# A change to a kernel

A Trainium2 kernel in Tile for eight cores. Each change is traced through the code before it is run; then its result is given, and at the end why.

## The inputs

From the reference program:

~~~python
D_MODEL = 1024
BATCH = 1
SEQ = 512
DEPTH = 2
DEC_BATCH = 1
DEC_SEQ = 1024
PAST_LEN = 128
N_HEADS = 8
N_KV_HEADS = 2
HEAD_DIM = 64
ATT_WIDTH = N_HEADS * HEAD_DIM
KV_WIDTH = N_KV_HEADS * HEAD_DIM
WINDOW = 128
BLOCK = 128
ROPE_DIM = HEAD_DIM // 4
ROPE_THETA = 500000.0
F_GROUPS = 4
F_GROUP_DIM = 128
F_WIDTH = F_GROUPS * F_GROUP_DIM
PLE_DIM = 256
EPS = 1e-6
SPLITS = [ATT_WIDTH, KV_WIDTH, KV_WIDTH, ATT_WIDTH, F_WIDTH, F_WIDTH, D_MODEL, D_MODEL]
IN_WIDTH = sum(SPLITS)
SPLIT_IDX = list(np.cumsum(SPLITS)[:-1])
kernel_name = "hybrid_window_gqa_fnet_gated_encoder"
_drawn_inputs = setup_float32
def setup_float32(seed: int = 0) -> dict:
    key = jax.random.key(0)
    ks = jax.random.split(key, 16)
    f32 = jnp.float32
    nrm = lambda k, shape, scale: jax.random.normal(k, shape, f32) * scale
    return {
        "x_prompt": nrm(ks[0], (BATCH, SEQ, D_MODEL), 1.0),
        "x_sample": nrm(ks[1], (DEC_BATCH, DEC_SEQ, D_MODEL), 1.0),
        "p_prompt": nrm(ks[2], (DEPTH, BATCH, SEQ, PLE_DIM), 1.0),
        "p_sample": nrm(ks[3], (DEPTH, DEC_BATCH, DEC_SEQ, PLE_DIM), 1.0),
        "ln1": 1.0 + nrm(ks[4], (DEPTH, D_MODEL), 0.01),
        "w_in": nrm(ks[5], (DEPTH, D_MODEL, IN_WIDTH), D_MODEL ** -0.5),
        "sink": nrm(ks[6], (DEPTH, N_HEADS), 0.5),
        "w_fmix": nrm(ks[7], (DEPTH, F_GROUPS, F_GROUP_DIM, F_GROUP_DIM), F_GROUP_DIM ** -0.5),
        "w_ao": nrm(ks[8], (DEPTH, ATT_WIDTH, D_MODEL), ATT_WIDTH ** -0.5),
        "w_fo": nrm(ks[9], (DEPTH, F_WIDTH, D_MODEL), F_WIDTH ** -0.5),
        "w_out": nrm(ks[10], (DEPTH, D_MODEL, D_MODEL), 0.5 * D_MODEL ** -0.5),
        "w_pe": nrm(ks[11], (DEPTH, PLE_DIM, D_MODEL), 0.5 * PLE_DIM ** -0.5),
        "ln_pg": 1.0 + nrm(ks[12], (DEPTH, D_MODEL), 0.01),
        "w_pg": nrm(ks[13], (DEPTH, D_MODEL, D_MODEL), D_MODEL ** -0.5),
        "ln_f": 1.0 + nrm(ks[14], (D_MODEL,), 0.01),
    }
def setup_float32(seed=0):
    import zlib
    import numpy as np
    out = dict(_drawn_inputs(seed))
    spreads = {}
    factors = {'ln1': 8.0, 'sink': 8.0, 'ln_pg': 8.0, 'ln_f': 5.745}
    for name, (base, spread) in spreads.items():
        noise = np.random.default_rng([zlib.crc32(name.encode()), seed]).standard_normal(out[name].shape)
        drawn = base * np.exp(spread * noise) if base else spread * noise
        out[name] = __import__('jax').numpy.asarray(drawn.astype(out[name].dtype))
    for name, factor in factors.items():
        out[name] = (out[name] * factor).astype(out[name].dtype)
    return out
def setup_inputs():
    return {k: jnp.asarray(v).astype(jnp.bfloat16) for k, v in setup_float32(0).items()}
~~~

## The kernel

This version passes the check below.

~~~python
import contextlib
import ml_dtypes
import numpy as np
import concourse.bass as bass
from concourse import mybir
F32 = mybir.dt.float32
F16 = mybir.dt.float16
BF = mybir.dt.bfloat16
I32 = mybir.dt.int32
ALU = mybir.AluOpType
ACT = mybir.ActivationFunctionType
NC_ = 8
P = 128
D = 1024
KC = 8
TS, TP = 128, 64
T = TS + TP
W = 1344
GROUP = [list(range(8))]
EPS = 1e-6
def input_shard_spec():
    tok = ("core_a", "core_b", "hbm")
    return {
        "x_prompt": (None, tok, None),
        "x_sample": (None, tok, None),
        "p_prompt": (None, None, tok, None),
        "p_sample": (None, None, tok, None),
    }
def _tables():
    core = np.arange(8)
    inv = 500000.0 ** (-np.arange(0, 16, 2) / 16.0)
    rope = np.zeros((8, P, 2, T))
    rope[:, :, 0, :] = 1.0
    for c in core:
        pos = np.concatenate([TS * c + np.arange(TS), TP * c + np.arange(TP)])
        ang = pos[None, :] * inv[:, None]
        for base in (0, 64):
            rope[c, base : base + 8, 0] = np.cos(ang)
            rope[c, base + 8 : base + 16, 0] = np.cos(ang)
            rope[c, base : base + 8, 1] = -np.sin(ang)
            rope[c, base + 8 : base + 16, 1] = np.sin(ang)
    mask = np.zeros((8, P, 704))
    q = np.arange(P)[:, None]
    k = np.arange(384)[None, :]
    qp = (np.arange(P) % 64)[:, None]
    kp = np.arange(320)[None, :]
    for c in core:
        j = TS * (c - 1) + k
        ok = (np.abs(k - TS - q) <= 128) & (j >= 0) & (j < 1024)
        mask[c, :, :384] = np.where(ok, 0.0, -1e30)
        j = TP * (c - 2) + kp
        ok = (np.abs(kp - 128 - qp) <= 128) & (j >= 0) & (j < 512)
        mask[c, :, 384:] = np.where(ok, 0.0, -1e30)
    fs = np.zeros((8, P, 4, 2, 128))
    fp = np.zeros((8, P, 4, 2, 64))
    b = np.arange(P)[:, None]
    bp = (np.arange(P) % 64)[:, None]
    for c in core:
        for jj in range(4):
            for par in range(2):
                t = TS * c + 2 * np.arange(64)[None, :] + par
                th = 2 * np.pi * (((128 * jj + b) * t) % 1024) / 1024
                fs[c, :, jj, par, :64] = np.cos(th) / np.sqrt(1024)
                fs[c, :, jj, par, 64:] = np.sin(th) / np.sqrt(1024)
                t = TP * c + 2 * np.arange(32)[None, :] + par
                th = 2 * np.pi * (((64 * jj + bp) * t) % 512) / 512
                fp[c, :, jj, par, :32] = np.cos(th) / np.sqrt(512)
                fp[c, :, jj, par, 32:] = np.sin(th) / np.sqrt(512)
    four = np.concatenate([fs.reshape(8, P, 1024), fp.reshape(8, P, 512)], axis=2)
    a = np.arange(P)
    th = 2 * np.pi * ((a[:, None] * a[None, :]) % 128) / 128
    chan = np.concatenate([np.cos(th), -np.sin(th)], axis=1) / np.sqrt(128)
    four = np.concatenate([four, np.broadcast_to(chan[None], (8, P, 256))], axis=2)
    return (
        rope.reshape(8, P, 2 * T).astype(np.float32),
        mask.astype(ml_dtypes.bfloat16),
        four.astype(np.float16),
        np.eye(P).astype(ml_dtypes.bfloat16),
    )
def kernel(tc, ins, outs):
    nc = tc.nc
    rope_d, mask_d, four_d, eye_d = (
        nc.inline_tensor(a, name=n) for a, n in zip(_tables(), ("c_rope", "c_mask", "c_four", "c_eye"))
    )
    pid = nc.partition_id()
    PARTS = ((0, TS, TS), (TS, T, TP))
    with contextlib.ExitStack() as st:
        const = st.enter_context(tc.tile_pool(name="const", bufs=1))
        wpool = st.enter_context(tc.tile_pool(name="wts", bufs=9))
        big = st.enter_context(tc.tile_pool(name="big", bufs=1))
        work = st.enter_context(tc.tile_pool(name="work", bufs=2))
        psum = st.enter_context(tc.tile_pool(name="psum", bufs=8, space=bass.MemoryType.PSUM))
        def ps(name="ps"):
            return psum.tile([P, 512], F32, tag="ps", name=name)
        stage = big.tile([P, 6144], BF, name="stage", tag="sd")
        xs = stage[:, 0:1024]
        xp = stage[0:TP, 1024:2048]
        psm = stage[:, 2048:2560].rearrange("p (l c) -> p l c", l=2)
        ppr = stage[0:TP, 2560:3072].rearrange("p (l c) -> p l c", l=2)
        wmix = stage[:, 3072:4096].rearrange("p (l g d) -> p l g d", l=2, g=4)
        nc.sync.dma_start(out=xs, in_=ins["x_sample"][0])
        eyeb = const.tile([P, P], BF, name="eyeb")
        nc.scalar.dma_start(out=eyeb[:], in_=eye_d[:, :])
        nc.sync.dma_start(out=xp, in_=ins["x_prompt"][0])
        gl = const.tile([32, P], BF, name="gl")
        nc.scalar.dma_start(out=gl[0:16, :], in_=ins["ln1"].rearrange("l (c p) -> (l c) p", p=P))
        nc.sync.dma_start(out=gl[16:32, :], in_=ins["ln_pg"].rearrange("l (c p) -> (l c) p", p=P))
        glf = const.tile([KC, P], BF, name="glf")
        half = const.tile([P, 1], F32, name="half")
        nc.gpsimd.memset(half[:], -0.5)
        warm = const.tile([P, 1], F32, name="warm")
        nc.scalar.activation(out=warm[:], in_=half[:], func=ACT.Exp)
        def wslab(src, kc, cols):
            t = wpool.tile([P, 4096], BF, tag="w", name="w")
            v = t[:, : kc * cols].rearrange("p (k c) -> p k c", k=kc)
            nc.sync.dma_start(out=v, in_=src.rearrange("(k p) c -> p k c", p=P))
            return v
        rope = const.tile([P, 2, T], F32, name="rope")
        mask = const.tile([P, 704], BF, name="mask")
        four = const.tile([P, 1792], F16, name="four")
        four_s = four[:, 0:1024].rearrange("p (j r c) -> p j r c", j=4, r=2)
        four_p = four[:, 1024:1536].rearrange("p (j r c) -> p j r c", j=4, r=2)
        chan = four[:, 1536:1792].rearrange("p (a t) -> p a t", a=2)
        sink_b = const.tile([P, 2, 2, 4], BF, name="sink_b")
        def tables_a():
            nc.sync.dma_start(out=rope[:].rearrange("p a t -> p (a t)"), in_=rope_d[bass.ds(pid, 1)].rearrange("a p f -> (a p) f"))
        def tables_b():
            nc.sync.dma_start(out=mask[:], in_=mask_d[bass.ds(pid, 1)].rearrange("a p f -> (a p) f"))
            nc.sync.dma_start(
                out=sink_b[:].rearrange("p l b i -> p (l b i)"),
                in_=ins["sink"].rearrange("l h -> (l h)").rearrange("(a d) -> a d", a=1).partition_broadcast(P).rearrange("p a h -> p (a h)"),
            )
            nc.sync.dma_start(out=four[:], in_=four_d[bass.ds(pid, 1)].rearrange("a p f -> (a p) f"))
            nc.sync.dma_start(out=wmix.rearrange("p l g d -> p (l g) d"), in_=ins["w_fmix"].rearrange("l g c d -> c (l g) d"))
            nc.sync.dma_start(out=psm, in_=ins["p_sample"][:, 0].rearrange("l t c -> t l c"))
            nc.sync.dma_start(out=ppr, in_=ins["p_prompt"][:, 0].rearrange("l t c -> t l c"))
            nc.sync.dma_start(out=glf[:], in_=ins["ln_f"].rearrange("(c p) -> c p", p=P))
        def load_first(l):
            wi = ins["w_in"][l]
            w = {}
            w["kv"] = wslab(wi[:, 512:768], 8, 256)
            w["u"] = wslab(wi[:, 1280:1792], 8, 512)
            if l == 0:
                tables_a()
            w["q"] = wslab(wi[:, 0:512], 8, 512)
            w["ga"] = wslab(wi[:, 768:1280], 8, 512)
            w["gf"] = wslab(wi[:, 1792:2304], 8, 512)
            w["mga"] = [wslab(wi[:, 2304:2816], 8, 512)]
            return w
        def load_rest(l, w, gate):
            wi = ins["w_in"][l]
            t = wpool.tile([P, 4096], BF, tag="w", name="w")
            nc.scalar.copy(out=t[0:1, 0:1], in_=gate)
            v = t[:].rearrange("p (k c) -> p k c", k=8)
            nc.sync.dma_start(out=v, in_=wi[:, 2816:3328].rearrange("(k p) c -> p k c", p=P))
            w["mga"].append(v)
            if l == 0:
                tables_b()
            w["mgf"] = [wslab(wi[:, 3328 + 512 * i : 3840 + 512 * i], 8, 512) for i in range(2)]
            w["fo"] = wslab(ins["w_fo"][l], 4, 1024)
            t = wpool.tile([P, 4096], BF, tag="w", name="w")
            w["ao"] = t[:].rearrange("p (k c) -> p k c", k=4)
            for b in range(2):
                nc.sync.dma_start(
                    out=w["ao"][64 * b : 64 * b + 64], in_=ins["w_ao"][l][256 * b : 256 * b + 256].rearrange("(i d) c -> d i c", d=64)
                )
            w["out"] = [wslab(ins["w_out"][l][:, 512 * i : 512 * i + 512], 8, 512) for i in range(2)]
            w["pe"] = wslab(ins["w_pe"][l], 2, 1024)
            w["pg"] = [wslab(ins["w_pg"][l][:, 512 * i : 512 * i + 512], 8, 512) for i in range(2)]
        eyef = const.tile([P, P], F32, name="eyef")
        nc.gpsimd.tensor_copy(out=eyef[:], in_=eyeb[:])
        eyeh = const.tile([P, P], F16, name="eyeh")
        nc.gpsimd.tensor_copy(out=eyeh[:], in_=eyeb[:])
        ones = const.tile([P, 1], BF, name="ones")
        nc.gpsimd.memset(ones[:], 1.0)
        h = big.tile([P, KC, T], F32, name="h")
        h2 = big.tile([P, KC, T], BF, name="h2")
        for j in range(KC):
            tp = psum.tile([P, T], BF, tag="ps", name="xt")
            nc.tensor.transpose(tp[:, 0:TS], xs[:, j * P : (j + 1) * P], eyeb[:])
            nc.tensor.transpose(tp[:, TS:T], xp[:, j * P : (j + 1) * P], eyeb[0:TP, 0:TP])
            nc.vector.tensor_copy(out=h[:, j, :], in_=tp[:])
            nc.scalar.activation(out=h2[:, j, :], in_=tp[:], func=ACT.Square)
        gcol = const.tile([P, 40], F32, name="gcol")
        tp = psum.tile([P, 32], BF, tag="ps", name="gt")
        nc.tensor.transpose(tp[:], gl[:], eyeb[0:32, 0:32])
        nc.vector.tensor_copy(out=gcol[:, 0:32], in_=tp[:])
        pT = big.tile([P, 2, 2, T], BF, name="pT")
        mix = const.tile([P, 2, 2, 4, P], F16, name="mix")
        sk = const.tile([P, 2, 4, 3], F32, name="sk")
        def prepare():
            tp = psum.tile([P, KC], BF, tag="ps", name="gt")
            nc.tensor.transpose(tp[:], glf[:], eyeb[0:KC, 0:KC])
            nc.vector.tensor_copy(out=gcol[:, 32:40], in_=tp[:])
            for l in range(2):
                for c in range(2):
                    tp = psum.tile([P, T], BF, tag="ps", name="pt")
                    nc.tensor.transpose(tp[:, 0:TS], psm[:, l, c * P : (c + 1) * P], eyeb[:])
                    nc.tensor.transpose(tp[:, TS:T], ppr[:, l, c * P : (c + 1) * P], eyeb[0:TP, 0:TP])
                    nc.vector.tensor_copy(out=pT[:, l, c, :], in_=tp[:])
            for l in range(2):
                for cs in range(2):
                    m = ps("mix")
                    nc.tensor.matmul(m[:], lhsT=chan[:, cs, :], rhs=wmix[:, l].rearrange("p g d -> p (g d)"), start=True, stop=True)
                    nc.scalar.copy(out=mix[:, l, cs].rearrange("p g d -> p (g d)"), in_=m[:])
        def sinks():
            for l in range(2):
                for b in range(2):
                    o = slice(64 * b, 64 * b + 64)
                    nc.vector.tensor_copy(out=sk[:, l, :, b], in_=sink_b[:, l, b, :])
                    nc.vector.tensor_copy(out=sk[o, l, :, 2], in_=sink_b[o, l, b, :])
        def inv_rms(part):
            a, b, n = PARTS[part]
            s = ps("stat")
            for rr in range(P // n):
                for j in range(KC):
                    nc.tensor.matmul(s[rr * n : (rr + 1) * n, 0:1], lhsT=h2[:, j, a:b], rhs=ones[:], start=j == 0, stop=j == KC - 1)
            x = work.tile([P, 1], F32, name="nx")
            nc.vector.tensor_scalar(x[:], s[:, 0:1], 1.0 / D, EPS, op0=ALU.mult, op1=ALU.add)
            r = work.tile([P, 1], F32, name="nr")
            nc.gpsimd.tensor_tensor(r[:], x[:], half[:], op=ALU.pow)
            return r
        def bcast_r(r, part):
            a, b, n = PARTS[part]
            rp = ps("rb")
            nc.tensor.transpose(rp[:, 0:n], r[0:n, 0:1].to_broadcast([n, P]), eyef[0:n, 0:n])
            return rp
        allg = big.tile([P, 12, W], F16, name="allg", tag="allg")
        nc.gpsimd.memset(allg[:, 0:2, 768:W], 0.0)
        nc.gpsimd.memset(allg[:, 10:12, 768:W], 0.0)
        shuf = [(i + 8) if i < 8 else (i - 8) if i < 16 else i for i in range(32)]
        for l in range(2):
            w = load_first(l)
            hh = big.tile([P, KC, T], F16, name="hh")
            hl = big.tile([P, KC, T], F16, name="hl", tag="hl")
            mine = big.tile([P, W], F16, name="mine")
            g0 = 8 * l
            def hn_hi(rp, part):
                a, b, n = PARTS[part]
                for j in range(KC):
                    nc.vector.scalar_tensor_tensor(hh[:, j, a:b], h[:, j, a:b], gcol[:, g0 + j : g0 + j + 1], rp[:, 0:n], op0=ALU.mult, op1=ALU.mult)
            def hn_lo(rp, part):
                a, b, n = PARTS[part]
                for j in range(KC):
                    t32 = work.tile([P, TS], F32, name="t32", bufs=3)
                    nc.vector.scalar_tensor_tensor(t32[:, 0:n], h[:, j, a:b], gcol[:, g0 + j : g0 + j + 1], rp[:, 0:n], op0=ALU.mult, op1=ALU.mult)
                    eng = nc.vector if part else nc.gpsimd
                    eng.tensor_tensor(hl[:, j, a:b], t32[:, 0:n], hh[:, j, a:b], op=ALU.subtract)
            def zpair(slab, cols, lo=False):
                z = ps("z")
                for n, c in enumerate(cols):
                    o = z[:, n * T : (n + 1) * T]
                    for k in range(KC):
                        nc.tensor.matmul(o, lhsT=slab[:, k, c : c + P], rhs=hh[:, k, :], start=k == 0, stop=(k == KC - 1) and not lo)
                    if lo:
                        for k in range(KC):
                            nc.tensor.matmul(o, lhsT=slab[:, k, c : c + P], rhs=hl[:, k, :], start=False, stop=k == KC - 1)
                return z
            def zheads(slab, heads, lo=False):
                z = ps("zh")
                for n, i in enumerate(heads):
                    acts = (hh, hl) if lo else (hh,)
                    for x, act in enumerate(acts):
                        for k in range(KC):
                            for b in range(2):
                                c = 256 * b + 64 * i
                                nc.tensor.matmul(
                                    z[64 * b : 64 * b + 64, n * T : (n + 1) * T], lhsT=slab[:, k, c : c + 64], rhs=act[:, k, :],
                                    start=x == 0 and k == 0, stop=x == len(acts) - 1 and k == KC - 1,
                                )
                return z
            def view2(z):
                return z[:, 0 : 2 * T].rearrange("p (n t) -> p n t", n=2)
            def rope_apply(z, n, hi, lo, scale, free):
                z3 = z[:, 0 : n * T].rearrange("p (n t) -> p n t", n=n)
                eng = nc.gpsimd if free else nc.vector
                qs = work.tile([P, n, T], F32, tag="qs", name="qs")
                nc.scalar.mul(out=qs[:], in_=z3, mul=scale)
                qr = work.tile([P, n, T], F32, tag="qr", name="qr")
                nc.vector.stream_shuffle(qr[:], qs[:], shuf)
                cosb = rope[:, 0:1, :].to_broadcast([P, n, T])
                sinb = rope[:, 1:2, :].to_broadcast([P, n, T])
                eng.tensor_tensor(qs[:], qs[:], cosb, op=ALU.mult)
                nc.vector.tensor_tensor(qr[:], qr[:], sinb, op=ALU.mult)
                nc.vector.tensor_tensor(qs[:], qs[:], qr[:], op=ALU.add)
                nc.scalar.copy(out=hi, in_=qs[:])
                nc.vector.tensor_tensor(lo, qs[:], hi, op=ALU.subtract)
            rp0 = bcast_r(inv_rms(0), 0)
            hn_hi(rp0, 0)
            rp1 = bcast_r(inv_rms(1), 1)
            hn_hi(rp1, 1)
            hn_lo(rp0, 0)
            hn_lo(rp1, 1)
            us = ps("us")
            for k in range(KC):
                nc.tensor.matmul(us[:], lhsT=hh[:, k, 0:TS], rhs=w["u"][:, k, :], start=k == 0, stop=k == KC - 1)
            nc.scalar.copy(out=mine[:, 0:512], in_=us[:])
            vs = ps("vs")
            for k in range(KC):
                nc.tensor.matmul(vs[:, 0:P], lhsT=hh[:, k, 0:TS], rhs=w["kv"][:, k, P : 2 * P], start=k == 0, stop=k == KC - 1)
            nc.scalar.copy(out=mine[:, 1152:1280], in_=vs[:, 0:P])
            up = ps("up")
            vp = ps("vp")
            for k in range(KC):
                for rr in range(2):
                    o = slice(64 * rr, 64 * rr + 64)
                    nc.tensor.matmul(up[o, 0:256], lhsT=hh[:, k, TS:T], rhs=w["u"][:, k, 256 * rr : 256 * rr + 256], start=k == 0, stop=k == KC - 1)
            for k in range(KC):
                for rr in range(2):
                    o = slice(64 * rr, 64 * rr + 64)
                    nc.tensor.matmul(vp[o, 0:64], lhsT=hh[:, k, TS:T], rhs=w["kv"][:, k, P + 64 * rr : P + 64 * rr + 64], start=k == 0, stop=k == KC - 1)
            zk = zpair(w["kv"], [0], lo=True)
            rope_apply(zk, 1, mine[:, 768:960].unsqueeze(1), mine[:, 960:1152].unsqueeze(1), 1.0, True)
            nc.scalar.copy(out=mine[:, 512:768], in_=up[:, 0:256])
            nc.vector.tensor_copy(out=mine[:, 1280:1344], in_=vp[:, 0:64])
            dst = allg[:, 2:10, :]
            with tc.collective(replica_groups=GROUP, shared_outs=[dst], sems=1) as cc:
                inc = cc.remote_dma_broadcast_einops(dst, mine[:], remote_sem=cc.sems[0], repeat="R p c -> S p R c")
                cc.wait_inc(cc.sems[0], inc, acquire=[dst])
            qh = big.tile([P, 4, T], F16, name="qh")
            ql = big.tile([P, 4, T], F16, name="ql")
            for n in range(2):
                z = zheads(w["q"], (2 * n, 2 * n + 1), lo=True)
                rope_apply(z, 2, qh[:, 2 * n : 2 * n + 2, :], ql[:, 2 * n : 2 * n + 2, :], 0.125, False)
                if n == 0:
                    load_rest(l, w, qh[0:1, 0, 0:1])
            sga = big.tile([P, 4, T], F16, name="sga")
            sgf = big.tile([P, 4, T], F16, name="sgf")
            tha = big.tile([P, KC, T], F16, name="tha")
            thf = big.tile([P, KC, T], F16, name="thf")
            def silu(z, dstt):
                th = work.tile([P, 2 * T], F32, tag="th", name="th")[:].rearrange("p (e t) -> p e t", e=2)
                nc.scalar.activation(out=th, in_=view2(z), func=ACT.Tanh, scale=0.5)
                nc.vector.scalar_tensor_tensor(dstt, th, 1.0, view2(z), op0=ALU.add, op1=ALU.mult)
            for n in range(2):
                silu(zheads(w["ga"], (2 * n, 2 * n + 1)), sga[:, 2 * n : 2 * n + 2, :])
            for n in range(2):
                silu(zpair(w["gf"], (256 * n, 256 * n + P)), sgf[:, 2 * n : 2 * n + 2, :])
            def gate(name, dstt, n):
                z = zpair(w[name][n // 2], (256 * (n % 2), 256 * (n % 2) + P))
                nc.scalar.activation(out=dstt[:, 2 * n : 2 * n + 2, :], in_=view2(z), func=ACT.Tanh, scale=0.5)
            kws = big.tile([P, 2, 3, TS], F16, name="kws")
            kwp = big.tile([P, 2, 5, TP], F16, name="kwp")
            vws = big.tile([P, 3, P], F16, name="vws")
            vwp = big.tile([P, 5, TP], F16, name="vwp")
            for b in range(2):
                nc.vector.tensor_copy(out=kws[:, b], in_=allg[:, bass.ds(pid + 1, 3), 768 + 192 * b : 896 + 192 * b])
                nc.vector.tensor_copy(out=kwp[:, b], in_=allg[:, bass.ds(pid, 5), 896 + 192 * b : 960 + 192 * b])
            nc.gpsimd.tensor_copy(out=vws[:], in_=allg[:, bass.ds(pid + 1, 3), 1152:1280])
            nc.gpsimd.tensor_copy(out=vwp[:], in_=allg[:, bass.ds(pid, 5), 1280:1344])
            a16 = big.tile([P, 4, T], F16, name="a16")
            sd = big.tile([P, 2, 4, 768], F16, name="sd", tag="sd")
            cu = big.tile([P, 4, 2, T], F16, name="cu", tag="hl")
            f16 = big.tile([P, 4, T], F16, name="f16")
            mf = big.tile([P, KC, T], F16, name="mf")
            U = [dict() for _ in range(4)]
            TERMS = ((qh, 0), (ql, 0), (qh, 1))
            def score_s(i):
                u = U[i]
                u["s"] = [ps("s0"), ps("s1")]
                for n, (a, b) in enumerate(TERMS):
                    for rr in range(2):
                        o = slice(64 * rr, 64 * rr + 64)
                        nc.tensor.matmul(
                            u["s"][rr][:, 0:384], lhsT=a[o, i, 0:TS], rhs=kws[o, b].rearrange("p s k -> p (s k)"), start=n == 0, stop=n == 2
                        )
            def score_p(i):
                u = U[i]
                u["sp"] = ps("sp")
                for n, (a, b) in enumerate(TERMS):
                    for rr in range(2):
                        o = slice(64 * rr, 64 * rr + 64)
                        nc.tensor.matmul(
                            u["sp"][o, 0:320], lhsT=a[o, i, TS:T], rhs=kwp[o, b].rearrange("p s k -> p (s k)"), start=n == 0, stop=n == 2
                        )
            def softmax(i):
                u = U[i]
                st3 = work.tile([P, 5, 3], F32, name="st3", bufs=3)
                mx, nm, es, sm, ri = (st3[:, x, :] for x in range(5))
                s32 = [work.tile([P, 384], F32, name="s32", bufs=4) for _ in range(2)] + [work.tile([P, 320], F32, name="s3")]
                src = [u["s"][0][:, 0:384], u["s"][1][:, 0:384], u["sp"][:, 0:320]]
                for x in range(3):
                    mk = mask[:, 0:384] if x < 2 else mask[:, 384:704]
                    nc.vector.tensor_tensor_reduce(
                        s32[x][:], src[x], mk, 1.0, sk[:, l, i, x : x + 1], op0=ALU.add, op1=ALU.max, accum_out=mx[:, x : x + 1]
                    )
                nc.vector.tensor_scalar_mul(nm, mx, -1.0)
                nc.vector.tensor_tensor(es, sk[:, l, i, :], mx, op=ALU.subtract)
                u["p"] = [work.tile([P, 384], F16, name="pr", bufs=4) for _ in range(2)] + [work.tile([P, 320], F16, name="pq")]
                for x in range(3):
                    nc.scalar.activation(out=u["p"][x][:], in_=s32[x][:], func=ACT.Exp, bias=nm[:, x : x + 1], accum_out=sm[:, x : x + 1])
                nc.scalar.activation(out=es, in_=es, func=ACT.Exp)
                nc.vector.tensor_tensor(sm, sm, es, op=ALU.add)
                nc.vector.reciprocal(ri, sm)
                u["d"] = []
                for x in range(3):
                    dg = work.tile([P, P], F16, name="dg", bufs=6)
                    nc.vector.tensor_scalar(dg[:], eyeh[:], ri[:, x : x + 1], None, op0=ALU.mult)
                    u["d"].append(dg)
            def trans_s(i):
                u = U[i]
                u["t"] = [None] * 3
                for rr in range(2):
                    ptp = ps("ptp")
                    for kb in range(3):
                        nc.tensor.matmul(ptp[:, kb * P : (kb + 1) * P], lhsT=u["p"][rr][:, kb * P : (kb + 1) * P], rhs=u["d"][rr][:], start=True, stop=True)
                    u["t"][rr] = work.tile([P, 384], F16, name="pts", bufs=4)
                    if rr == 0:
                        nc.scalar.copy(out=u["t"][rr][:], in_=ptp[:, 0:384])
                    else:
                        nc.vector.tensor_copy(out=u["t"][rr][:], in_=ptp[:, 0:384])
            def trans_p(i):
                u = U[i]
                qtp = ps("qtp")
                for kb in range(5):
                    for rr in range(2):
                        o = slice(64 * rr, 64 * rr + 64)
                        nc.tensor.matmul(qtp[o, kb * 64 : kb * 64 + 64], lhsT=u["p"][2][o, kb * 64 : kb * 64 + 64], rhs=u["d"][2][o, o], start=True, stop=True)
                u["tp"] = work.tile([P, 320], F16, name="qts")
                nc.scalar.copy(out=u["tp"][:], in_=qtp[:, 0:320])
            def value_p(i):
                u = U[i]
                aq = ps("aq")
                for kb in range(5):
                    for rr in range(2):
                        o = slice(64 * rr, 64 * rr + 64)
                        nc.tensor.matmul(aq[o, 0:64], lhsT=vwp[o, kb, :], rhs=u["tp"][o, kb * 64 : kb * 64 + 64], start=kb == 0, stop=kb == 4)
                nc.vector.scalar_tensor_tensor(a16[:, i, TS:T], aq[:, 0:64], 1.0 / 32, sga[:, i, TS:T], op0=ALU.mult, op1=ALU.mult)
            def value_s(i):
                u = U[i]
                at = ps("at")
                for kb in range(3):
                    for rr in range(2):
                        nc.tensor.matmul(
                            at[64 * rr : 64 * rr + 64, 0:TS], lhsT=vws[:, kb, 64 * rr : 64 * rr + 64],
                            rhs=u["t"][rr][:, kb * P : (kb + 1) * P], start=kb == 0, stop=kb == 2,
                        )
                nc.vector.scalar_tensor_tensor(a16[:, i, 0:TS], at[:, 0:TS], 1.0 / 32, sga[:, i, 0:TS], op0=ALU.mult, op1=ALU.mult)
            def fold(j):
                nc.gpsimd.tensor_tensor(sd[:, 0, j], allg[:, 2 + j, 0:768], allg[:, 6 + j, 0:768], op=ALU.add)
                nc.vector.tensor_tensor(sd[:, 1, j], allg[:, 2 + j, 0:768], allg[:, 6 + j, 0:768], op=ALU.subtract)
            def seq_s(gp):
                z = ps("cus")
                for n in range(2):
                    g = 2 * gp + n
                    for par in range(2):
                        o = z[:, n * 256 + par * 128 : n * 256 + par * 128 + 128]
                        for j in range(4):
                            nc.tensor.matmul(o, lhsT=sd[:, par, j, g * P : (g + 1) * P], rhs=four_s[:, j, par, :], start=j == 0, stop=j == 3)
                for n in range(2):
                    src = z[:, n * 256 : n * 256 + 256].rearrange("p (r c m) -> p c m r", r=2, c=2)
                    nc.scalar.copy(out=cu[:, 2 * gp + n, :, 0:TS].rearrange("p c (m r) -> p c m r", r=2), in_=src)
            def seq_p():
                zz = [ps("cup0"), ps("cup1")]
                for n in range(2):
                    for par in range(2):
                        for j in range(4):
                            for rr in range(2):
                                o = slice(64 * rr, 64 * rr + 64)
                                oo = zz[rr][:, n * 128 + par * 64 : n * 128 + par * 64 + 64]
                                nc.tensor.matmul(oo, lhsT=sd[o, par, j, 512 + n * P : 512 + (n + 1) * P], rhs=four_p[o, j, par, :], start=j == 0, stop=j == 3)
                for rr in range(2):
                    for n in range(2):
                        src = zz[rr][:, n * 128 : n * 128 + 128].rearrange("p (r c m) -> p c m r", r=2, c=2)
                        nc.vector.tensor_copy(out=cu[:, 2 * rr + n, :, TS:T].rearrange("p c (m r) -> p c m r", r=2), in_=src)
            def mixing(gp):
                z = ps("y")
                for n in range(2):
                    g = 2 * gp + n
                    for cs in range(2):
                        nc.tensor.matmul(z[:, n * T : (n + 1) * T], lhsT=mix[:, l, cs, g, :], rhs=cu[:, g, cs, :], start=cs == 0, stop=cs == 1)
                nc.vector.scalar_tensor_tensor(f16[:, 2 * gp : 2 * gp + 2, :], view2(z), 1.0 / 32, sgf[:, 2 * gp : 2 * gp + 2, :], op0=ALU.mult, op1=ALU.mult)
            def merge(name, act, n):
                z = ps("m")
                for e in range(2):
                    c = (2 * n + e) * P
                    for k in range(4):
                        nc.tensor.matmul(z[:, e * T : (e + 1) * T], lhsT=w[name][:, k, c : c + P], rhs=act[:, k, :], start=k == 0, stop=k == 3)
                return view2(z)
            def merge_f(n):
                nc.vector.scalar_tensor_tensor(mf[:, 2 * n : 2 * n + 2, :], thf[:, 2 * n : 2 * n + 2, :], 1.0, merge("fo", f16, n), op0=ALU.add, op1=ALU.mult)
            FILL = [
                [lambda: gate("mga", tha, 0), lambda: gate("mga", tha, 1)],
                [lambda: gate("mga", tha, 2), lambda: gate("mga", tha, 3)],
                [lambda: gate("mgf", thf, 0), lambda: gate("mgf", thf, 1)],
                [lambda: gate("mgf", thf, 2), lambda: gate("mgf", thf, 3)],
                [lambda: (seq_s(0), seq_s(1)), lambda: (mixing(0), mixing(1), merge_f(0))],
                [lambda: (merge_f(1), merge_f(2)), lambda: merge_f(3)],
            ]
            for t in range(6):
                if t == 3 and l == 0:
                    prepare()
                if t < 4:
                    score_s(t)
                if t == 4:
                    seq_p()
                if 1 <= t < 5:
                    trans_p(t - 1)
                if 2 <= t:
                    value_p(t - 2)
                if t < 4:
                    score_p(t)
                    if t == 0 and l == 0:
                        sinks()
                    softmax(t)
                if t < 4:
                    fold(t)
                FILL[t][0]()
                if 1 <= t < 5:
                    trans_s(t - 1)
                FILL[t][1]()
                if 2 <= t:
                    value_s(t - 2)
            m16 = big.tile([P, KC, T], F16, name="m16", tag="m16")
            for n in range(4):
                t_ = work.tile([P, 2 * T], F32, tag="mt", name="mt")[:].rearrange("p (e t) -> p e t", e=2)
                nc.vector.scalar_tensor_tensor(t_, tha[:, 2 * n : 2 * n + 2, :], 1.0, merge("ao", a16, n), op0=ALU.add, op1=ALU.mult)
                nc.vector.tensor_tensor(m16[:, 2 * n : 2 * n + 2, :], t_, mf[:, 2 * n : 2 * n + 2, :], op=ALU.add)
            def dense(slabs, act, part, grp):
                a, b, n = PARTS[part]
                for g in range(0, KC, grp):
                    z = ps("o")
                    for e in range(grp):
                        c = ((g + e) % 4) * P
                        for k in range(KC):
                            nc.tensor.matmul(z[:, e * n : (e + 1) * n], lhsT=slabs[(g + e) // 4][:, k, c : c + P], rhs=act[:, k, a:b], start=k == 0, stop=k == KC - 1)
                    yield slice(g, g + grp), z[:, 0 : grp * n].rearrange("p (e t) -> p e t", e=grp)
            def square(gs, part):
                a, b, n = PARTS[part]
                nc.scalar.activation(out=h2[:, gs, a:b], in_=h[:, gs, a:b], func=ACT.Square)
            def out_proj(part, grp):
                a, b, n = PARTS[part]
                for gs, z in dense(w["out"], m16, part, grp):
                    nc.vector.scalar_tensor_tensor(h[:, gs, a:b], z, 8.0, h[:, gs, a:b], op0=ALU.mult, op1=ALU.add)
                    square(gs, part)
            out_proj(0, 2)
            r0 = inv_rms(0)
            out_proj(1, 4)
            pes = big.tile([P, KC, T], F16, name="pes")
            for n in range(4):
                z = ps("pe")
                for e in range(2):
                    c = (2 * n + e) * P
                    for k in range(2):
                        nc.tensor.matmul(z[:, e * T : (e + 1) * T], lhsT=w["pe"][:, k, c : c + P], rhs=pT[:, l, k, :], start=k == 0, stop=k == 1)
                nc.scalar.mul(out=pes[:, 2 * n : 2 * n + 2, :], in_=view2(z), mul=0.5)
            hg = big.tile([P, KC, T], F16, name="hh")
            def hg_part(r, part):
                a, b, n = PARTS[part]
                rp = bcast_r(r, part)
                for j in range(KC):
                    nc.vector.scalar_tensor_tensor(hg[:, j, a:b], h[:, j, a:b], gcol[:, 16 + g0 + j : 17 + g0 + j], rp[:, 0:n], op0=ALU.mult, op1=ALU.mult)
            def pg_part(part, grp):
                a, b, n = PARTS[part]
                for gs, z in dense(w["pg"], hg, part, grp):
                    th = work.tile([P, 2 * T], F32, tag="th", name="tg")[:, 0 : grp * n].rearrange("p (e t) -> p e t", e=grp)
                    nc.scalar.activation(out=th, in_=z, func=ACT.Tanh, scale=0.5)
                    t_ = work.tile([P, 2 * T], F32, tag="mt", name="mg")[:, 0 : grp * n].rearrange("p (e t) -> p e t", e=grp)
                    nc.vector.scalar_tensor_tensor(t_, th, 1.0, pes[:, gs, a:b], op0=ALU.add, op1=ALU.mult)
                    nc.vector.tensor_tensor(h[:, gs, a:b], h[:, gs, a:b], t_, op=ALU.add)
                    square(gs, part)
            hg_part(r0, 0)
            r1 = inv_rms(1)
            hg_part(r1, 1)
            pg_part(0, 2)
            pg_part(1, 4)
        hb = big.tile([P, KC, T], BF, name="hb", tag="m16")
        ymine = big.tile([P, 1536], BF, name="mine")
        ht = psum.tile([P, D], BF, tag="ps", name="ht")
        hq = psum.tile([P, D], BF, tag="ps", name="hq")
        r0 = inv_rms(0)
        for j in range(KC):
            nc.scalar.activation(out=hb[:, j, 0:TS], in_=h[:, j, 0:TS], func=ACT.Copy, scale=gcol[:, 32 + j : 33 + j])
            nc.tensor.transpose(ht[:, j * P : (j + 1) * P], hb[:, j, 0:TS], eyeb[:])
        r1 = inv_rms(1)
        for c in range(2):
            s = slice(512 * c, 512 * c + 512)
            nc.vector.tensor_scalar_mul(ymine[:, s], ht[:, s], r0[:, 0:1])
        for j in range(KC):
            nc.scalar.activation(out=hb[:, j, TS:T], in_=h[:, j, TS:T], func=ACT.Copy, scale=gcol[:, 32 + j : 33 + j])
            o = 64 * (j // 4)
            nc.tensor.transpose(hq[o : o + 64, (j % 4) * P : (j % 4 + 1) * P], hb[:, j, TS:T], eyeb[:])
        nc.vector.tensor_scalar_mul(ymine[:, 1024:1536], hq[:, 0:512], r1[:, 0:1])
        yall = big.tile([P, 8, 1536], BF, name="yall", tag="allg")
        with tc.collective(replica_groups=GROUP, shared_outs=[yall[:]], sems=1) as cc:
            inc = cc.remote_dma_broadcast_einops(yall[:], ymine[:], remote_sem=cc.sems[0], repeat="R p c -> S p R c")
            cc.wait_inc(cc.sems[0], inc, acquire=[yall[:]])
        o_p, o_s = outs[0], outs[1]
        nc.sync.dma_start(out=o_s[0].rearrange("(r p) d -> p r d", p=P), in_=yall[:, :, 0:1024])
        for rr in range(2):
            nc.scalar.dma_start(
                out=o_p[0][:, 512 * rr : 512 * rr + 512].rearrange("(r p) d -> p r d", p=TP),
                in_=yall[64 * rr : 64 * rr + 64, :, 1024:1536],
            )
~~~

## The check

Each version is built for the chip and then run in the instruction-level simulator with its race detector on. The run must end, and the outputs must be finite and agree with the reference within bounds. A version can fail by a data race, a semaphore race, a deadlock, NaN or inf, wrong values, a read of memory that it has not written, or a refusal by the build. The simulator fills memory that was never written with NaN and refuses most reads of bytes that still belong to an earlier tile. Tile gives a tile its slot at its first write; tiles of one tag take their slots in the order in which the code first writes them, while other ready work may be reordered; a deadlock over slots is found when the kernel is built. The race detector takes semaphore waits and drains, with what follows from them, as order. Queue order serves between TensorE's matmuls and transposes, except in the row-tile case below; on another engine it does not order a compute instruction's write after an earlier compute instruction's read, whatever the distance. It also counts as data races, when nothing orders them, two engines on one PSUM bank and 32-partition quadrant, reads included; two matmuls from different row tiles of one tiling mode into one bank and quadrant; and two Pool instructions in which different Q7 cores both read or both write the same 16 partitions, the cores being counted from each operand's start partition. A wait on an engine's compute instruction covers its earlier compute instructions. Most reads of SBUF or PSUM bytes last written under another tensor's name are refused, padding included.

## Change 1, to the kernel above

~~~diff
--- before.py
+++ after.py
@@ -3,6 +3,7 @@
 import numpy as np
 import concourse.bass as bass
 from concourse import mybir
+from concourse.replica_groups import get_cc_xor_peer_info
 F32 = mybir.dt.float32
 F16 = mybir.dt.float16
 BF = mybir.dt.bfloat16
@@ -226,7 +227,7 @@
             nc.tensor.transpose(rp[:, 0:n], r[0:n, 0:1].to_broadcast([n, P]), eyef[0:n, 0:n])
             return rp
         allg = big.tile([P, 12, W], F16, name="allg", tag="allg")
-        nc.gpsimd.memset(allg[:, 0:2, 768:W], 0.0)
+        nc.gpsimd.memset(allg[:, 0:2, :], 0.0)
         nc.gpsimd.memset(allg[:, 10:12, 768:W], 0.0)
         shuf = [(i + 8) if i < 8 else (i - 8) if i < 16 else i for i in range(32)]
         for l in range(2):
@@ -566,29 +567,47 @@
             pg_part(1, 4)
         hb = big.tile([P, KC, T], BF, name="hb", tag="m16")
         ymine = big.tile([P, 1536], BF, name="mine")
-        ht = psum.tile([P, D], BF, tag="ps", name="ht")
-        hq = psum.tile([P, D], BF, tag="ps", name="hq")
-        r0 = inv_rms(0)
-        for j in range(KC):
-            nc.scalar.activation(out=hb[:, j, 0:TS], in_=h[:, j, 0:TS], func=ACT.Copy, scale=gcol[:, 32 + j : 33 + j])
-            nc.tensor.transpose(ht[:, j * P : (j + 1) * P], hb[:, j, 0:TS], eyeb[:])
-        r1 = inv_rms(1)
-        for c in range(2):
-            s = slice(512 * c, 512 * c + 512)
-            nc.vector.tensor_scalar_mul(ymine[:, s], ht[:, s], r0[:, 0:1])
-        for j in range(KC):
-            nc.scalar.activation(out=hb[:, j, TS:T], in_=h[:, j, TS:T], func=ACT.Copy, scale=gcol[:, 32 + j : 33 + j])
-            o = 64 * (j // 4)
-            nc.tensor.transpose(hq[o : o + 64, (j % 4) * P : (j % 4 + 1) * P], hb[:, j, TS:T], eyeb[:])
-        nc.vector.tensor_scalar_mul(ymine[:, 1024:1536], hq[:, 0:512], r1[:, 0:1])
         yall = big.tile([P, 8, 1536], BF, name="yall", tag="allg")
-        with tc.collective(replica_groups=GROUP, shared_outs=[yall[:]], sems=1) as cc:
-            inc = cc.remote_dma_broadcast_einops(yall[:], ymine[:], remote_sem=cc.sems[0], repeat="R p c -> S p R c")
-            cc.wait_inc(cc.sems[0], inc, acquire=[yall[:]])
         o_p, o_s = outs[0], outs[1]
-        nc.sync.dma_start(out=o_s[0].rearrange("(r p) d -> p r d", p=P), in_=yall[:, :, 0:1024])
-        for rr in range(2):
-            nc.scalar.dma_start(
-                out=o_p[0][:, 512 * rr : 512 * rr + 512].rearrange("(r p) d -> p r d", p=TP),
-                in_=yall[64 * rr : 64 * rr + 64, :, 1024:1536],
-            )
+        def to_rank0(cc, sem, c0, c1):
+            piece = yall[:, 1:8, c0:c1]
+            for arm in tc.SwitchCoreId([mybir.EngineType.Pool]):
+                r = arm.logical % 8
+                if r == 0:
+                    cc.wait_entry_barrier(synchronizes=[yall[:]])
+                    cc.wait_inc(sem, sum(bin(peer(arm, q).peer_dma_mask).count("1") for q in range(1, 8)), acquire=[piece])
+                else:
+                    to = get_cc_xor_peer_info(arm.logical, r, node_id_4=arm.node_id_4)
+                    cc.remote_dma(
+                        yall[:, r, c0:c1], ymine[:, c0:c1], remote_sem=sem,
+                        pid=to.peer_pid, routing_id=to.peer_routing_id, dma_engine_mask=to.peer_dma_mask,
+                    )
+        def peer(arm, q):
+            return get_cc_xor_peer_info(arm.logical - arm.logical % 8 + q, q, node_id_4=arm.node_id_4)
+        with tc.collective(replica_groups=GROUP, shared_outs=[yall[:]], sems=2) as cc:
+            ht = psum.tile([P, D], BF, tag="ps", name="ht")
+            r0 = inv_rms(0)
+            for j in range(KC):
+                nc.scalar.activation(out=hb[:, j, 0:TS], in_=h[:, j, 0:TS], func=ACT.Copy, scale=gcol[:, 32 + j : 33 + j])
+                nc.tensor.transpose(ht[:, j * P : (j + 1) * P], hb[:, j, 0:TS], eyeb[:])
+            for c in range(2):
+                s = slice(512 * c, 512 * c + 512)
+                nc.vector.tensor_scalar_mul(ymine[:, s], ht[:, s], r0[:, 0:1])
+            to_rank0(cc, cc.sems[0], 0, 1024)
+            with tc.If(pid == 0):
+                nc.sync.dma_start(out=o_s[0][0:P, :], in_=ymine[:, 0:1024])
+                nc.sync.dma_start(out=o_s[0][P:, :].rearrange("(r p) d -> p r d", p=P), in_=yall[:, 1:8, 0:1024])
+            hq = psum.tile([P, D], BF, tag="ps", name="hq")
+            r1 = inv_rms(1)
+            for j in range(KC):
+                nc.scalar.activation(out=hb[:, j, TS:T], in_=h[:, j, TS:T], func=ACT.Copy, scale=gcol[:, 32 + j : 33 + j])
+                o = 64 * (j // 4)
+                nc.tensor.transpose(hq[o : o + 64, (j % 4) * P : (j % 4 + 1) * P], hb[:, j, TS:T], eyeb[:])
+            nc.vector.tensor_scalar_mul(ymine[:, 1024:1536], hq[:, 0:512], r1[:, 0:1])
+            to_rank0(cc, cc.sems[1], 1024, 1536)
+            with tc.If(pid == 0):
+                for rr in range(2):
+                    o = slice(64 * rr, 64 * rr + 64)
+                    c = slice(512 * rr, 512 * rr + 512)
+                    nc.sync.dma_start(out=o_p[0][0:TP, c], in_=ymine[o, 1024:1536])
+                    nc.sync.dma_start(out=o_p[0][TP:, c].rearrange("(r p) d -> p r d", p=TP), in_=yall[o, 1:8, 1024:1536])
~~~

### Trace

1. The hunks in order.
- Import: adds `get_cc_xor_peer_info`.
- Memset: `allg[:, 0:2, 768:W]` becomes `allg[:, 0:2, :]`, on Pool.
- Tail: the final broadcast into `yall` becomes two gathers onto rank 0, columns 0:1024 and 1024:1536, with `sems=2`. `ht`, `hq` and the scaling of `hb` and `ymine` move inside the collective. The output DMAs move under `tc.If(pid == 0)`, all on the sync queue, with row block 0 read from `ymine`.

2. Memset. A row is 1344 × 2 = 2688 bytes, so rows 0:2 cover bytes 0 to 5376 per partition. The layer collective writes `dst = allg[:, 2:10, :]`, from byte 5376 on. Does the larger memset meet a remote write? The ranges end and start at 5376, so no. The two Pool memsets start at the same partition, so each Q7 core writes its own 16 partitions in both. Folds read rows 2 to 9, and the window copies read only columns 768 and up, so values do not change.

3. Sizes. `yall` is 8 × 1536 × 2 = 24576 bytes in the `allg` slot of 12 × 2688 = 32256. `ymine` is 3072 bytes in tag `mine`, as before. No pool grows. `yall` row 0 (bytes 0 to 3072) is now written by nobody under the name `yall`. Is it read? The DMAs read `yall[:, 1:8, 0:1024]` and `yall[o, 1:8, 1024:1536]`; row 0's data come from `ymine`. Row 0 is never read.

4. Coverage on rank 0. For r = 1, sender 1 writes `yall[:, 1, 0:1024]`, then `[:, 1, 1024:1536]`; r = 4 and r = 7 do the same in rows 4 and 7. The union is rows 1:8, all 1536 columns, 128 partitions. The destination of sender r is peer r XOR r = 0, from `get_cc_xor_peer_info(arm.logical, r, ...)`. All bytes read were sent.

5. Output indices. `o_s[0][0:P, :]` takes 128 rows from `ymine[:, 0:1024]`. `o_s[0][P:, :]` is 896 rows as `(r p) d`, r = 7, matching `yall[:, 1:8, 0:1024]`. For the prompt, `o_p[0][0:TP, c]` is 64 × 512 from `ymine[o, 1024:1536]`, with partitions 0:64 giving columns 0:512 and 64:128 giving 512:1024. `o_p[0][TP:, c]` is 448 rows, r = 7 and p = 64. Transposes j = 0 to 3 go to partitions 0:64 and j = 4 to 7 to 64:128, so the column split agrees.

6. Semaphore counts. Rank 0 waits for `sum(bin(peer(arm, q).peer_dma_mask).count("1") for q in range(1, 8))`. On its arm `arm.logical % 8` is 0, so `peer` calls the helper with logical base + q and XOR q, exactly the arguments sender q uses. Each sender's engines are those in `to.peer_dma_mask`. The Trainium skill states that a DMA's completion counts its participating engines, each adding one after its data; a sum of mask bits has that form. The remote helper's own increment is not printed. `peer` is defined after `to_rank0` but before its first call, so the name resolves.

7. Could increments of piece 1 satisfy the wait of piece 0, or the reverse? Piece 0 uses `cc.sems[0]` and piece 1 `cc.sems[1]`; each wait needs every increment of its own semaphore. The skill warns of two DMAs in flight sharing one semaphore, and separate semaphores avoid that. On ranks 1 to 7 nothing increments or waits on these two.

8. Remote writes against old readers. `yall` replaces `allg`, whose last readers are the layer-1 folds and window copies. Could sender 3 write rank 0 before its fold has finished? `shared_outs=[yall[:]]` ties the ready signal to that slot, as it did before, and rank 0 calls `cc.wait_entry_barrier(synchronizes=[yall[:]])`. The sender's wait inside `cc.remote_dma` is not printed; the former call also had no explicit wait in the text.

9. The entry barrier is waited for twice on rank 0, once per `to_rank0`. Would the second hang? That needs a wait that consumes its count, and the method's body is not printed. A second threshold wait on a value already reached would pass. The printed lines show no cycle: senders' first piece needs their own `ymine` and rank 0's readiness, and rank 0's wait needs the senders.

10. Piece 1 against reads of piece 0. The sync DMA on rank 0 reads `yall` columns 0:1024 while peers may write 1024:1536: disjoint bytes. Locally, `ymine[:, 1024:1536]` is written by VectorE while sends and the sync DMA may still be reading 0:1024: disjoint too. Nothing rewrites `ymine` later, so a slow send has no later writer to race. The second acquire names only columns 1024:1536.

11. Control flow. `tc.If(pid == 0)` holds only DMAs on sync; they depend on `ymine` writes and the acquired piece. Tile schedules an If as a unit, and nothing inside the first If depends on the second piece. The sends sit in a Pool switch, and their source waits for VectorE's `tensor_scalar_mul`. No remote send waits for an output DMA on another core.

12. PSUM and engines. `ht` is 1024 × 2 = 2048 bytes, one bank; `hq` likewise, of which 512 columns are used. With 8 slots, `ht`, a stat tile, `hq` and another stat tile cause no exhaustion. VectorE reads `ht` after its eight transposes and `hq` after both quadrant halves; dependencies are per bank. `r0` and `r1` come from `nr` with two buffers, and `r0` has been consumed before `hq` is scaled. Scalars are `[P, 1]` fp32. The skill's 4-byte rule for narrow PSUM writes concerns VectorE and ScalarE, not these transposes, whose pairs are even.

13. Ranks 1 to 7 now write no output at all. Formerly each core wrote both full outputs. Whether the comparison takes rank 0 or every core is not in the printed lines; `input_shard_spec` names only inputs. If every core's copy were compared, unwritten memory would appear as NaN. The explicit gather onto rank 0 fits a result taken from rank 0, though this line is not closed by the code.

14. Weighing. No printed line orders anything wrongly, leaves read bytes unwritten or changes a value on rank 0. The riskiest new access is the sync DMA's read of `yall[:, 1:8, 0:1024]`, closed by `cc.wait_inc(sem, ..., acquire=[piece])` with the full mask sum. The remaining doubts are the repeated entry barrier and the outputs absent on the other ranks, with a hang or NaN as their respective forms. The forecast is a pass.

Verdict before the run: it passes the check (chance of passing: 66 in 100).

### Result

The version passed the check.

## Why change 1 passed

A near version read memory that it had not written, or went out of bounds:

~~~text
concourse.bass_interp.WorkerFailure: Worker process crashed during simulation: 6 (exit code 1)
Worker 6 raised RuntimeError: Attempt to read data for sbuf tensor yall_3375 (id: 306) accessed memory that's potentially conflicting with
- allg_188 (line 229, id: 25)
~~~

From that version to this one:

~~~diff
--- before.py
+++ after.py
@@ -595,6 +595,7 @@
                 nc.vector.tensor_scalar_mul(ymine[:, s], ht[:, s], r0[:, 0:1])
             to_rank0(cc, cc.sems[0], 0, 1024)
-            nc.sync.dma_start(out=o_s[0][0:P, :], in_=ymine[:, 0:1024])
-            nc.sync.dma_start(out=o_s[0][P:, :].rearrange("(r p) d -> p r d", p=P), in_=yall[:, 1:8, 0:1024])
+            with tc.If(pid == 0):
+                nc.sync.dma_start(out=o_s[0][0:P, :], in_=ymine[:, 0:1024])
+                nc.sync.dma_start(out=o_s[0][P:, :].rearrange("(r p) d -> p r d", p=P), in_=yall[:, 1:8, 0:1024])
             hq = psum.tile([P, D], BF, tag="ps", name="hq")
             r1 = inv_rms(1)
@@ -605,7 +606,8 @@
             nc.vector.tensor_scalar_mul(ymine[:, 1024:1536], hq[:, 0:512], r1[:, 0:1])
             to_rank0(cc, cc.sems[1], 1024, 1536)
-            for rr in range(2):
-                o = slice(64 * rr, 64 * rr + 64)
-                c = slice(512 * rr, 512 * rr + 512)
-                nc.scalar.dma_start(out=o_p[0][0:TP, c], in_=ymine[o, 1024:1536])
-                nc.scalar.dma_start(out=o_p[0][TP:, c].rearrange("(r p) d -> p r d", p=TP), in_=yall[o, 1:8, 1024:1536])
+            with tc.If(pid == 0):
+                for rr in range(2):
+                    o = slice(64 * rr, 64 * rr + 64)
+                    c = slice(512 * rr, 512 * rr + 512)
+                    nc.sync.dma_start(out=o_p[0][0:TP, c], in_=ymine[o, 1024:1536])
+                    nc.sync.dma_start(out=o_p[0][TP:, c].rearrange("(r p) d -> p r d", p=TP), in_=yall[o, 1:8, 1024:1536])
~~~

The gather fills `yall[:, 1:8, ...]` on rank 0 only. On the other cores nothing is written under the name `yall`; its slot, tag `allg`, still holds `allg` bytes. The place to break was therefore the output reads of `yall`.

In the near version those DMAs stood outside any core test, so every core read `yall`. Worker 6 was refused: its read of `yall_3375` hit bytes "potentially conflicting with" `allg_188`. The check's rule decides: most reads of bytes last written under another tensor's name are refused, and this one was. `with tc.If(pid == 0):` keeps ranks 1 to 7 from issuing either group of reads. The near version also had the prompt stores on `nc.scalar`; the message concerns the read, not the queue.

On rank 0 the reads cover `yall[:, 1:8, 0:1024]` and `yall[o, 1:8, 1024:1536]`, exactly what senders 1 to 7 push, while row 0 comes from `ymine`. `cc.wait_inc(sem, ..., acquire=[piece])` executes nothing itself; it makes rank 0's later reads of `piece` wait for the count. The totals differ by arm: the other arms announce none, and a reader after the switch waits for the largest total, so rank 0's stores wait for the full mask sum. One semaphore per piece keeps the counts apart.

On a chip. No chip run of this version is shown, and a pass in the simulator leaves that open.

The trace in hindsight. The forecast was right; steps 3, 4 and 6 decide rank 0's side. Step 11 passes over the `tc.If(pid == 0)` guard as control flow and never says that ranks 1 to 7 would otherwise read `allg` bytes under the name `yall`, the main risk.

Step 13, "Formerly each core wrote both full outputs", is true; the pass shows that outputs absent on ranks 1 to 7 are accepted. It rested on a guess about the comparison.

Step 7, "each wait needs every increment of its own semaphore", holds, though the wait acts on the later readers of `piece`. Steps 6, 8 and 9 lean on bodies not printed; the pass settles the mask count and the repeated `cc.wait_entry_barrier` for the simulator.

Step 7's close, "On ranks 1 to 7 nothing increments or waits on these two", is false: the join after the switch pads the arms that announced less up to the largest total, and the end of the kernel waits for every announced count.

To carry over. When a broadcast to all cores becomes a gather onto one, check that every later read of the destination is confined to the receiving core, since elsewhere the slot still holds an earlier tile's bytes.
